# A change to a kernel

A Trainium2 kernel in Tile for eight cores. Each change is traced through the code before it is run; then its result is given, and at the end why.

## The inputs

From the reference program:

~~~python
D_MODEL = 2048
BATCH = 1
SEQ = 512
DEPTH = 1
DIFF_HEADS = 8
DIFF_D = 64
NSA_HEADS = 8
NSA_KV = 2
NSA_GROUP = NSA_HEADS // NSA_KV
NSA_DK = 128
NSA_DV = 128
CMP_LEN = 32
CMP_STRIDE = 16
CMP_HIDDEN = 256
SLC_LEN = 64
SLC_TOPK = 16
WINDOW = 512
N_BUCKETS = 32
MAX_DISTANCE = 128
D_FF = 5632
CONV_W = 3
Q_BLOCK = 128
EPS = 1e-6
NEG = -1e30
FORCE = 1e30
TINY = 1e-30
DIFF_QK = DIFF_HEADS * 2 * DIFF_D
DIFF_V = DIFF_HEADS * 2 * DIFF_D
NSA_Q = NSA_HEADS * NSA_DK
NSA_K = NSA_KV * NSA_DK
NSA_V = NSA_KV * NSA_DV
N_GATES = NSA_HEADS * 3
SPLIT_SIZES = (DIFF_QK, DIFF_QK, DIFF_V, NSA_Q, NSA_K, NSA_V, NSA_K, NSA_V, NSA_K, NSA_V, N_GATES)
IN_COLS = 2 * DIFF_QK + DIFF_V + NSA_Q + 3 * (NSA_K + NSA_V) + N_GATES
MIX_WIDTH = DIFF_HEADS * 2 * DIFF_D + NSA_HEADS * NSA_DV
kernel_name = 'hybrid_diffattn_nsa_convglu_block'
_drawn_inputs = setup_float32
def setup_float32(seed: int = 0) -> dict:
    key = jax.random.key(0)
    ks = jax.random.split(key, 24)
    f32 = jnp.float32
    def nrm(k, shape, scale):
        return jax.random.normal(k, shape, f32) * scale
    def gain(k, shape):
        return 1.0 + 0.05 * jax.random.normal(k, shape, f32)
    return {
        'x': nrm(ks[0], (BATCH, SEQ, D_MODEL), 1.0),
        'pre_mix_norm': gain(ks[1], (DEPTH, D_MODEL)),
        'w_in': nrm(ks[2], (DEPTH, D_MODEL, IN_COLS), D_MODEL ** -0.5),
        'lambda_q1': nrm(ks[3], (DEPTH, DIFF_D), 0.1),
        'lambda_k1': nrm(ks[4], (DEPTH, DIFF_D), 0.1),
        'lambda_q2': nrm(ks[5], (DEPTH, DIFF_D), 0.1),
        'lambda_k2': nrm(ks[6], (DEPTH, DIFF_D), 0.1),
        'diff_subln': gain(ks[7], (DEPTH, 2 * DIFF_D)),
        'cmp_pos_k': nrm(ks[8], (DEPTH, CMP_LEN, NSA_DK), 0.1),
        'cmp_pos_v': nrm(ks[9], (DEPTH, CMP_LEN, NSA_DV), 0.1),
        'cmp_k_w1': nrm(ks[10], (DEPTH, CMP_LEN * NSA_DK, CMP_HIDDEN), (CMP_LEN * NSA_DK) ** -0.5),
        'cmp_k_w2': nrm(ks[11], (DEPTH, CMP_HIDDEN, NSA_DK), CMP_HIDDEN ** -0.5),
        'cmp_v_w1': nrm(ks[12], (DEPTH, CMP_LEN * NSA_DV, CMP_HIDDEN), (CMP_LEN * NSA_DV) ** -0.5),
        'cmp_v_w2': nrm(ks[13], (DEPTH, CMP_HIDDEN, NSA_DV), CMP_HIDDEN ** -0.5),
        'rel_bias': nrm(ks[14], (N_BUCKETS, DIFF_HEADS + NSA_HEADS), 0.5),
        'w_out': nrm(ks[15], (DEPTH, MIX_WIDTH, D_MODEL), MIX_WIDTH ** -0.5),
        'post_mix_norm': gain(ks[16], (DEPTH, D_MODEL)),
        'pre_ffn_norm': gain(ks[17], (DEPTH, D_MODEL)),
        'w_up': nrm(ks[18], (DEPTH, D_MODEL, 2 * D_FF), D_MODEL ** -0.5),
        'conv_w': nrm(ks[19], (DEPTH, CONV_W, 2 * D_FF), CONV_W ** -0.5),
        'conv_b': nrm(ks[20], (DEPTH, 2 * D_FF), 0.01),
        'w_down': nrm(ks[21], (DEPTH, D_FF, D_MODEL), D_FF ** -0.5),
        'post_ffn_norm': gain(ks[22], (DEPTH, D_MODEL)),
    }
def setup_float32(seed=0):
    import zlib
    import numpy as np
    out = dict(_drawn_inputs(seed))
    spreads = {}
    factors = {'lambda_q2': 8.0, 'cmp_pos_k': 8.0, 'conv_b': 6.92}
    for name, (base, spread) in spreads.items():
        noise = np.random.default_rng([zlib.crc32(name.encode()), seed]).standard_normal(out[name].shape)
        drawn = base * np.exp(spread * noise) if base else spread * noise
        out[name] = __import__('jax').numpy.asarray(drawn.astype(out[name].dtype))
    for name, factor in factors.items():
        out[name] = (out[name] * factor).astype(out[name].dtype)
    return out
def setup_inputs():
    return {k: jnp.asarray(v).astype(jnp.bfloat16) for k, v in setup_float32(0).items()}
~~~

## The kernel

This version passes the check below. Parts that the changes do not touch are left out, as marked.

~~~python
import math
import numpy as np
import ml_dtypes
import concourse.bass as bass
from concourse import mybir
BF = mybir.dt.bfloat16
F32 = mybir.dt.float32
AF = mybir.ActivationFunctionType
OP = mybir.AluOpType
AX = mybir.AxisListType
GROUPS = [list(range(8))]
ALL = ("core_a", "core_b", "hbm")
D = 2048
EPS = 1e-6
TINY = 1e-30
NEG = -1e30
# ... lines 17 to 41 left out
def kernel(tc, ins, outs):
# ... lines 43 to 47 left out
    flip_d = nc.inline_tensor(np.eye(128, dtype=np.float32)[::-1].copy().astype(bf16), name="flip_c")
# ... lines 49 to 53 left out
    def ag(dst, src, pattern, stream):
        with tc.collective(replica_groups=GROUPS, shared_outs=[dst], sems=1, stream=stream) as cc:
            (recv,) = cc.sems
            inc = cc.remote_dma_broadcast_einops(dst, src, remote_sem=recv, repeat=pattern)
            cc.wait_inc(recv, inc, acquire=[dst])
    from contextlib import ExitStack
    es = ExitStack()
    with es:
        per = es.enter_context(tc.sbuf_pool(name="per", bufs=1))
        psa = es.enter_context(tc.psum_pool(name="psa", bufs=4))
        psb = es.enter_context(tc.psum_pool(name="psb", bufs=4))
        dram = es.enter_context(tc.tile_pool(name="dram", bufs=1, space=bass.MemoryType.DRAM))
        def bank_a(shape, dt=F32):
            return psa.tile(shape, dt, name="a", tag="a")
        def bank_b(shape, dt=F32):
            return psb.tile(shape, dt, name="b", tag="b")
# ... lines 70 to 74 left out
        ident = per.tile([128, 128], BF, name="ident")
# ... lines 76 to 78 left out
        cmask = per.tile([128, 4, 31], F32, name="cmask")
# ... lines 80 to 83 left out
        xres = per.tile([128, 4, 256], BF, name="xres")
# ... lines 85 to 89 left out
        nqT = per.tile([128, 512], BF, name="nqT")
        dv = per.tile([128, 4, 128], BF, name="dv")
        gates = per.tile([128, 4, 3], F32, name="gates")
        kvx = per.tile([128, 8, 576], BF, name="kvx")
        own = per.tile([128, 4, 576], BF, name="own")
        w2 = per.tile([128, 2, 2, 128], BF, name="w2")
        bt = [per.tile([128, 512], F32, name="bt%d" % h) for h in range(2)]
        vs = per.tile([128, 4, 128], BF, name="vs")
        vw = per.tile([128, 4, 128], BF, name="vw")
        kcT = per.tile([128, 31], BF, name="kcT")
        vc = per.tile([31, 128], BF, name="vc")
        pcT = per.tile([32, 4, 128], BF, name="pcT")
# ... lines 102 to 105 left out
        gcol = per.tile([128, 18], F32, name="gcol")
        convc = per.tile([128, 4, 12], F32, name="convc")
        neglam = per.tile([128, 1], F32, name="neglam")
        coef = per.tile([128, 4, 4], F32, name="coef")
        posT = per.tile([128, 2, 2, 16], F32, name="posT")
        hid = per.tile([128, 2, 2, 31], BF, name="hid")
        with tc.sbuf_pool(name="p1", bufs=1) as p1:
# ... lines 113 to 134 left out
            nc.sync.dma_start(out=ident[:], in_=ident_d[:, :])
# ... lines 136 to 139 left out
            def load_w(dst, c0, n, k0, k1, src0):
                nc.sync.dma_start(
                    out=dst[:, k0:k1, c0:c0 + n],
                    in_=w_in[0, k0 * 128:k1 * 128, bass.ds(src0, n)].rearrange("(k p) c -> p k c", p=128))
# ... lines 144 to 151 left out
            nc.vector.memset(tabs[32:33, :], NEG)
            nc.gpsimd.dma_start(out=tabs[0:32, 0:1], in_=ins["rel_bias"][:, bass.ds(gpid, 1)])
            nc.gpsimd.dma_start(out=tabs[0:32, 1:2], in_=ins["rel_bias"][:, bass.ds(gpid + 8, 1)])
# ... lines 155 to 159 left out
            nc.gpsimd.dma_start(out=cmask[:], in_=cmask_d[:, :, :])
# ... lines 161 to 163 left out
            tp = bank_b([128, 18], BF)
            nc.tensor.transpose(tp[:, 0:17], grow[:], ident[0:17, 0:17])
            nc.vector.tensor_copy(gcol[:, 0:17], tp[:, 0:17])
            nc.vector.tensor_scalar(out=gcol[:, 17:18], in0=gcol[:, 16:17], scalar1=1.0 - LAM_INIT, scalar2=None, op0=OP.mult)
            for t in range(4):
                for kb in range(4):
                    tp = bank_b([128, 4, 128], BF)
                    for j in range(4):
                        k = kb * 4 + j
                        nc.tensor.transpose(tp[:, j, :], xr[t][:, k * 128:(k + 1) * 128], ident[:])
                    if (t * 4 + kb) % 5 in (0, 2, 4):
                        nc.vector.tensor_tensor(
                            out=xT[:, kb * 4:kb * 4 + 4, t * 128:(t + 1) * 128], in0=tp[:],
                            in1=gcol[:, kb * 4:kb * 4 + 4].unsqueeze(2).broadcast_to([128, 4, 128]), op=OP.mult)
                    else:
                        for j in range(4):
                            k = kb * 4 + j
                            last_ev = nc.scalar.activation(xT[:, k, t * 128:(t + 1) * 128], tp[:, j, :], AF.Copy, scale=gcol[:, k:k + 1])
            acc = [bank_a([128, 512]) for _ in range(4)]
# ... lines 183 to 187 left out
            for h0, hn in ((0, 512), (512, 128)):
                tp = bank_b([2, 512])
                nc.tensor.matmul(tp[:, 0:hn], tabs[:], onehot[:, h0:h0 + hn], start=True, stop=True)
                nc.vector.tensor_copy(rrow[:, h0:h0 + hn], tp[:, 0:hn])
            nc.sync.dma_start(out=rdram[:], in_=rrow[:])
            for h in range(2):
                src = rdram[h:h + 1, :]
                hk = bass.AP(src.tensor, src.offset, [[1, 128], [1, 512]])
# ... lines 196 to 204 left out
            nc.sync.dma_start(out=xres[:], in_=x[0, :, bass.ds(pid * 256, 256)].rearrange("(t p) c -> p t c", p=128))
            fg = pid * 704
            fu = pid * 704 + 5632
            for (dst, n0, src) in ((crow[:, 0:3, :], 3, ins["conv_w"][0]), (crow[:, 3:4, :], 1, ins["conv_b"])):
                nc.sync.dma_start(out=dst[0:5], in_=src[:, bass.ds(fg, 640)].rearrange("j (i p) -> i j p", p=128))
                nc.sync.dma_start(out=dst[5:6, :, 0:64], in_=src[:, bass.ds(fg + 640, 64)].rearrange("j (i p) -> i j p", p=64))
                nc.sync.dma_start(out=dst[5:6, :, 64:128], in_=src[:, bass.ds(fu + 640, 64)].rearrange("j (i p) -> i j p", p=64))
                nc.sync.dma_start(out=dst[6:11], in_=src[:, bass.ds(fu, 640)].rearrange("j (i p) -> i j p", p=128))
            for i, nm in enumerate(("lambda_q1", "lambda_k1", "lambda_q2", "lambda_k2")):
                nc.sync.dma_start(out=lamv[:, i, :], in_=ins[nm][0:1, :].broadcast_to([128, 64]))
            nc.sync.dma_start(out=w2[:, 0, :, :], in_=ins["cmp_k_w2"][0].rearrange("(h p) c -> p h c", p=128))
            nc.sync.dma_start(out=w2[:, 1, :, :], in_=ins["cmp_v_w2"][0].rearrange("(h p) c -> p h c", p=128))
            nc.sync.dma_start(out=g1b[:], in_=ins["post_mix_norm"][0:1, :].broadcast_to([128, 256]))
            nc.sync.dma_start(out=g2b[:], in_=ins["pre_ffn_norm"][0:1, :].broadcast_to([128, 256]))
            nc.sync.dma_start(out=g3b[:], in_=ins["post_ffn_norm"][0:1, :].broadcast_to([128, 256]))
            for k0 in range(0, 16, 4):
                nc.sync.dma_start(out=wout[:, k0:k0 + 4, :], in_=ins["w_out"][0, k0 * 128:(k0 + 4) * 128, :].rearrange("(k p) c -> p k c", p=128))
            wup = ins["w_up"][0]
            for k in range(16):
                rows = slice(k * 128, (k + 1) * 128)
                nc.sync.dma_start(out=wu[:, k, 0:704], in_=wup[rows, bass.ds(fg, 704)])
                nc.sync.dma_start(out=wu[:, k, 704:768], in_=wup[rows, bass.ds(fu + 640, 64)])
                nc.sync.dma_start(out=wu[:, k, 768:1408], in_=wup[rows, bass.ds(fu, 640)])
            pass1(8, 16)
            with tc.issue_after(last_ev.ins):
                for t in range(4):
                    nc.scalar.activation(scr[:], xr[t][:], AF.Square, accum_out=ssx[:, t:t + 1])
            nc.vector.tensor_scalar(out=rs[:], in0=ssx[:], scalar1=1.0 / D, scalar2=EPS, op0=OP.mult, op1=OP.add)
            nc.gpsimd.tensor_tensor(out=rs[:], in0=rs[:], in1=mhalf[:], op=OP.pow)
            nc.vector.tensor_scalar(out=rsh[:], in0=rs[:], scalar1=0.5, scalar2=None, op0=OP.mult)
            rp = bank_b([128, 512])
            for t in range(4):
                nc.vector.tensor_scalar(out=dgf[:, t, :], in0=identf[:], scalar1=rs[:, t:t + 1], scalar2=None, op0=OP.mult)
                nc.tensor.matmul(rp[:, t * 128:(t + 1) * 128], onesf[:], dgf[:, t, :], start=True, stop=True)
            nc.vector.tensor_copy(rsb[:], rp[:])
            nc.vector.tensor_tensor(out=lamp[:], in0=lamv[:, 0:4:2, :], in1=lamv[:, 1:4:2, :], op=OP.mult)
            nc.vector.tensor_reduce(out=lams[:], in_=lamp[:], axis=AX.X, op=OP.add)
            tp = bank_b([128, 64], BF)
            nc.tensor.transpose(tp[:], prow[:], ident[0:64, 0:64])
            nc.vector.tensor_copy(posT[:], tp[:].rearrange("p (a b l) -> p a b l", a=2, b=2))
            tp = bank_b([128, 4, 12], BF)
            for j in range(4):
                nc.tensor.transpose(tp[:, j, 0:11], crow[:, j, :], ident[0:11, 0:11])
            nc.vector.tensor_copy(convc[:, :, 0:11], tp[:, :, 0:11])
            vpid = nc.vector.partition_id()
            kvsel = (vpid // 2) % 2
            nc.vector.tensor_copy(w1s[:], w1[:, bass.ds(kvsel, 1), :, :].rearrange("p a l h -> p (a l) h"))
            nc.vector.tensor_copy(pos_sel[:], posT[:].rearrange("p a b l -> p (a b) l")[:, bass.ds(vpid % 4, 1), :].rearrange("p a l -> p (a l)"))
            nc.vector.tensor_tensor(out=cmpT[:], in0=acc[0][:], in1=rsb[:], op=OP.mult)
            c3 = cmpT[:].rearrange("p (c l) -> p c l", l=16)
            nc.vector.tensor_tensor(
                out=blk[:], in0=c3[:, bass.ds(vpid % 2, 31), :],
                in1=pos_sel[:].unsqueeze(1).broadcast_to([128, 31, 16]), op=OP.add)
            nc.vector.tensor_tensor(out=exch[:, 0:512], in0=acc[1][:], in1=rsb[:], op=OP.mult)
            nc.vector.scalar_tensor_tensor(out=dqT[:], in0=acc[2][:], scalar=0.125, in1=rsb[:], op0=OP.mult, op1=OP.mult)
            nc.vector.tensor_tensor(out=dkT[:], in0=acc[3][:], in1=rsb[:], op=OP.mult)
            nqp = bank_a([128, 512])
            dvp = [bank_a([128, 2, 132]) for _ in range(2)]
            for k in range(16):
                nc.tensor.matmul(nqp[:], wB[:, k, 0:128], xT[:, k, :], start=k == 0, stop=k == 15)
            hp = bank_b([128, 2, 32])
            for h in range(2):
                for l in range(16):
                    nc.tensor.matmul(hp[:, h, 0:31], w1s[:, l, h * 128:(h + 1) * 128], blk[:, :, l], start=l == 0, stop=l == 15)
            nc.vector.tensor_copy(exch[:, 512:574].rearrange("p (h c) -> p h c", h=2), hp[:, :, 0:31])
            ag(kvx[:], exch[:], "R p f -> S p R f", "kv")
            for t in range(4):
                for k in range(16):
                    nc.tensor.matmul(dvp[t // 2][:, t % 2, 0:131], xT[:, k, t * 128:(t + 1) * 128], wB[:, k, 128:259],
                                     start=k == 0, stop=k == 15)
            for h in range(2):
                tp = bank_b([128, 512])
                nc.tensor.matmul(tp[:], flip[:], hank[h][:], start=True, stop=True)
                nc.vector.tensor_copy(bt[h][:], tp[:])
            nc.vector.scalar_tensor_tensor(out=nqT[:], in0=nqp[:], scalar=128.0 ** -0.5, in1=rsb[:], op0=OP.mult, op1=OP.mult)
            for t in range(4):
                nc.scalar.activation(dv[:, t, :], dvp[t // 2][:, t % 2, 0:128], AF.Copy, scale=rs[:, t:t + 1])
                nc.scalar.activation(gates[:, t, :], dvp[t // 2][:, t % 2, 128:131], AF.Tanh, scale=rsh[:, t:t + 1])
            nc.vector.tensor_scalar(out=gates[:], in0=gates[:], scalar1=0.5, scalar2=0.5, op0=OP.mult, op1=OP.add)
            nc.scalar.activation(lams[:], lams[:], AF.Exp)
            nc.vector.tensor_scalar(out=lams[:, 0:1], in0=lams[:, 0:1], scalar1=LAM_INIT, scalar2=None, op0=OP.add)
            nc.vector.tensor_tensor(out=neglam[:], in0=lams[:, 1:2], in1=lams[:, 0:1], op=OP.subtract)
            nc.vector.memset(coef[:, :, 0:1], 1.0)
            nc.vector.tensor_copy(coef[:, :, 1:2], neglam[:].unsqueeze(1).broadcast_to([128, 4, 1]))
            nc.vector.tensor_copy(coef[:, :, 2:4], gates[:, :, 1:3])
        p2 = es.enter_context(tc.sbuf_pool(name="p2", bufs=1, reuse_waits="tile"))
        at = es.enter_context(tc.sbuf_pool(name="at", bufs=2, reuse_waits="tile"))
        wd = p2.tile([128, 8, 5, 256], BF, name="wd")
        wdr = p2.tile([128, 8, 256], BF, name="wdr")
        h2T = p2.tile([128, 16, 514], BF, name="h2T")
        x2 = p2.tile([128, 4, 256], F32, name="x2")
        nc.vector.memset(h2T[:, :, 0:2], 0.0)
        wdn = ins["w_down"][0]
# ... lines 298 to 417 stand in the diff
                for R in range(8):
# ... lines 419 to 425 stand in the diff
            nc.scalar.activation(sc[:], y[:], AF.Square, accum_out=st[:, 0:1])
            nc.vector.tensor_tensor(out=yg[:], in0=y[:], in1=g1b[:], op=OP.mult)
            nc.vector.tensor_tensor_reduce(out=sc2[:], in0=xres[:, t, :], in1=yg[:], scale=2.0, scalar=0.0,
# ... lines 429 to 444 stand in the diff
            h2l = at.tile([128, 2, 128], BF, name="h2l")
            nc.vector.tensor_copy(h2l[:], tp[:])
            ag(h2T[:, :, 2 + t * 128:2 + (t + 1) * 128], h2l[:], "R p j f -> S p (R j) f", "h%d" % (t % 2))
        actA = [None] * 4
        def up_proj(t):
            rhs = slice(t * 128, t * 128 + 130)
            act = at.tile([128, 6, 128], BF, name="act", bufs=2)
            def conv(idx):
                u = bank_a([128, 130])
                for k in range(16):
                    nc.tensor.matmul(u[:], wu[:, k, idx * 128:(idx + 1) * 128], h2T[:, k, rhs], start=k == 0, stop=k == 15)
                cv = at.tile([128, 128], F32, name="cv", bufs=4)
                nc.scalar.activation(cv[:], u[:, 2:130], AF.Identity, bias=convc[:, 3, idx:idx + 1], scale=convc[:, 2, idx:idx + 1])
                nc.vector.scalar_tensor_tensor(out=cv[:], in0=u[:, 1:129], scalar=convc[:, 1, idx:idx + 1], in1=cv[:], op0=OP.mult, op1=OP.add)
                nc.vector.scalar_tensor_tensor(out=cv[:], in0=u[:, 0:128], scalar=convc[:, 0, idx:idx + 1], in1=cv[:], op0=OP.mult, op1=OP.add)
                return cv
            for i in range(5):
                cg = conv(i)
                ge = at.tile([128, 128], BF, name="ge")
                nc.scalar.activation(ge[:], cg[:], AF.Gelu_apprx_tanh)
                cu = conv(6 + i)
                nc.vector.tensor_tensor(out=act[:, i, :], in0=ge[:], in1=cu[:], op=OP.mult)
            cm = conv(5)
            ge = at.tile([128, 128], BF, name="ge")
            nc.scalar.activation(ge[64:128, :], cm[0:64, :], AF.Gelu_apprx_tanh)
            nc.vector.tensor_tensor(out=act[64:128, 5, :], in0=ge[64:128, :], in1=cm[64:128, :], op=OP.mult)
            nc.vector.memset(act[0:64, 5, :], 0.0)
            actA[t] = p2.tile([128, 8, 6, 128], BF, name="actA", tag="actA", bufs=2)
            ag(actA[t][:], act[:], "R p i f -> S p R i f", "act%d" % (t % 2))
        def down_proj(t):
            y = bank_b([128, 256])
            n = 0
            for R in range(8):
                for i in range(5):
                    nc.tensor.matmul(y[:], actA[t][:, R, i, :], wd[:, R, i, :], start=n == 0, stop=False)
                    n += 1
            for R in range(8):
                nc.tensor.matmul(y[:], actA[t][64:128, R, 5, :], wdr[64:128, R, :], start=False, stop=R == 7)
            st = at.tile([128, 4], F32, name="st3")
            yg = at.tile([128, 256], F32, name="yg3", tag="yg")
            sc = at.tile([128, 256], BF, name="sc")
            nc.vector.memset(st[:, 1:4], 0.0)
            nc.scalar.activation(sc[:], y[:], AF.Square, accum_out=st[:, 0:1])
            nc.vector.tensor_tensor(out=yg[:], in0=y[:], in1=g3b[:], op=OP.mult)
            stB = p2.tile([128, 8, 4], F32, name="stB", tag="stB", bufs=2)
            ag(stB[:], st[:], "R p f -> S p R f", "st%d" % (t % 2))
            tot = at.tile([128, 2], F32, name="tot3")
            nc.vector.tensor_reduce(out=tot[:, 0:1], in_=stB[:, :, 0], axis=AX.X, op=OP.add)
            rstd(tot[:, 1:2], tot[:, 0:1])
            fo = at.tile([128, 256], BF, name="fo")
            nc.vector.scalar_tensor_tensor(out=fo[:], in0=yg[:], scalar=tot[:, 1:2], in1=x2[:, t, :], op0=OP.mult, op1=OP.add)
# ... lines 496 to 514 stand in the diff
~~~

## The check

Each version is built for the chip and then run in the instruction-level simulator with its race detector on. The run must end, and the outputs must be finite and agree with the reference within bounds. A version can fail by a data race, a semaphore race, a deadlock, NaN or inf, wrong values, a read of memory that it has not written, or a refusal by the build. The simulator fills memory that was never written with NaN and refuses most reads of bytes that still belong to an earlier tile. Tile gives a tile its slot at its first write; tiles of one tag take their slots in the order in which the code first writes them, while other ready work may be reordered; a deadlock over slots is found when the kernel is built.

## Change 1, to the kernel above

~~~diff
--- before.py
+++ after.py
@@ -298,120 +298,143 @@
         for R in range(8):
             nc.sync.dma_start(out=wd[:, R, :, :], in_=wdn[R * 704:R * 704 + 640, :].rearrange("(i p) c -> p i c", p=128))
         nc.sync.dma_start(out=wdr[64:128, :, :], in_=wdn.rearrange("(r q) c -> q r c", q=704)[640:704])
+        kslT = own[:, 0, 0:512]
+        kwnT = own[:, 2, 0:512]
+        mixA = [p2.tile([128, 8, 2, 128], BF, name="mixA", tag="mixA%d" % (t % 2)) for t in range(4)]
+        stA = [p2.tile([128, 8, 4], F32, name="stA%d" % t) for t in range(4)]
         vgrp = nc.vector.partition_id() // 4
-        nc.vector.tensor_copy(own[:], kvx[:, bass.ds(vgrp * 4, 4), :])
-        for (src, dst) in ((1, vs), (3, vw)):
-            tp = bank_b([128, 4, 128], BF)
-            for t in range(4):
-                nc.tensor.transpose(tp[:, t, :], own[:, src, t * 128:(t + 1) * 128], ident[:])
-            nc.scalar.copy(dst[:], tp[:])
         hpre = p2.tile([128, 2, 62], F32, name="hpre")
-        nc.vector.tensor_tensor(out=hpre[:], in0=own[:, 0:4:2, 512:574], in1=own[:, 1:4:2, 512:574], op=OP.add)
-        nc.scalar.activation(hid[:].rearrange("p a h c -> p a (h c)"), hpre[:], AF.Gelu_apprx_tanh)
-        cp = bank_b([128, 32])
-        for h in range(2):
-            nc.tensor.matmul(cp[:, 0:31], w2[:, 0, h, :], hid[:, 0, h, :], start=h == 0, stop=h == 1)
-        nc.vector.tensor_copy(kcT[:], cp[:, 0:31])
-        cp = bank_b([31, 128])
-        for h in range(2):
-            nc.tensor.matmul(cp[:], hid[:, 1, h, :], w2[:, 1, h, :], start=h == 0, stop=h == 1)
-        nc.vector.tensor_copy(vc[:], cp[:])
         lc = p2.tile([128, 4, 31], F32, name="lc")
         cneg = p2.tile([128, 4, 31], F32, name="cneg")
         pc = p2.tile([128, 4, 32], BF, name="pc")
         cst = p2.tile([128, 3, 4], F32, name="cst")
-        nc.vector.tensor_scalar(out=cneg[:], in0=cmask[:], scalar1=1.0, scalar2=-NEG, op0=OP.subtract, op1=OP.mult)
-        lp = bank_b([128, 4, 32])
-        for t in range(4):
-            nc.tensor.matmul(lp[:, t, 0:31], nqT[:, t * 128:(t + 1) * 128], kcT[:], start=True, stop=True)
-        nc.vector.tensor_tensor(out=lc[:], in0=lp[:, :, 0:31], in1=cneg[:], op=OP.add)
-        nc.vector.tensor_reduce(out=cst[:, 0, :], in_=lc[:], axis=AX.X, op=OP.max)
-        nc.vector.tensor_tensor(out=lc[:], in0=lc[:], in1=cst[:, 0, :].unsqueeze(2).broadcast_to([128, 4, 31]), op=OP.subtract)
-        nc.scalar.activation(lc[:], lc[:], AF.Exp)
-        nc.vector.tensor_tensor(out=lc[:], in0=lc[:], in1=cmask[:], op=OP.mult)
-        nc.vector.tensor_reduce(out=cst[:, 1, :], in_=lc[:], axis=AX.X, op=OP.add)
-        nc.vector.tensor_scalar(out=cst[:, 1, :], in0=cst[:, 1, :], scalar1=TINY, scalar2=None, op0=OP.max)
-        nc.vector.reciprocal(out=cst[:, 1, :], in_=cst[:, 1, :])
-        nc.vector.tensor_tensor(out=cst[:, 2, :], in0=cst[:, 1, :], in1=gates[:, :, 0], op=OP.mult)
-        nc.vector.tensor_tensor(out=pc[:, :, 0:31], in0=lc[:], in1=cst[:, 2, :].unsqueeze(2).broadcast_to([128, 4, 31]), op=OP.mult)
-        tp = bank_b([32, 4, 128], BF)
-        for t in range(4):
-            nc.tensor.transpose(tp[0:31, t, :], pc[:, t, 0:31], ident[:])
-        nc.vector.tensor_copy(pcT[0:31], tp[0:31])
-        kslT = own[:, 0, 0:512]
-        kwnT = own[:, 2, 0:512]
-        mixA = [p2.tile([128, 8, 2, 128], BF, name="mixA", tag="mixA%d" % (t % 2)) for t in range(4)]
-        stA = [p2.tile([128, 8, 4], F32, name="stA%d" % t) for t in range(4)]
-        def attention(t):
+        def kv_prep():
+            nc.vector.tensor_copy(own[:], kvx[:, bass.ds(vgrp * 4, 4), :])
+            for (src, dst) in ((1, vs), (3, vw)):
+                tp = bank_b([128, 4, 128], BF)
+                for t in range(4):
+                    nc.tensor.transpose(tp[:, t, :], own[:, src, t * 128:(t + 1) * 128], ident[:])
+                nc.scalar.copy(dst[:], tp[:])
+        def cmp_kv():
+            nc.vector.tensor_tensor(out=hpre[:], in0=own[:, 0:4:2, 512:574], in1=own[:, 1:4:2, 512:574], op=OP.add)
+            nc.scalar.activation(hid[:].rearrange("p a h c -> p a (h c)"), hpre[:], AF.Gelu_apprx_tanh)
+            cp = bank_b([128, 32])
+            for h in range(2):
+                nc.tensor.matmul(cp[:, 0:31], w2[:, 0, h, :], hid[:, 0, h, :], start=h == 0, stop=h == 1)
+            nc.vector.tensor_copy(kcT[:], cp[:, 0:31])
+            cp = bank_b([31, 128])
+            for h in range(2):
+                nc.tensor.matmul(cp[:], hid[:, 1, h, :], w2[:, 1, h, :], start=h == 0, stop=h == 1)
+            nc.vector.tensor_copy(vc[:], cp[:])
+        def cmp_att():
+            nc.vector.tensor_scalar(out=cneg[:], in0=cmask[:], scalar1=1.0, scalar2=-NEG, op0=OP.subtract, op1=OP.mult)
+            lp = bank_b([128, 4, 32])
+            for t in range(4):
+                nc.tensor.matmul(lp[:, t, 0:31], nqT[:, t * 128:(t + 1) * 128], kcT[:], start=True, stop=True)
+            nc.vector.tensor_tensor(out=lc[:], in0=lp[:, :, 0:31], in1=cneg[:], op=OP.add)
+            nc.vector.tensor_reduce(out=cst[:, 0, :], in_=lc[:], axis=AX.X, op=OP.max)
+            nc.vector.tensor_tensor(out=lc[:], in0=lc[:], in1=cst[:, 0, :].unsqueeze(2).broadcast_to([128, 4, 31]), op=OP.subtract)
+            nc.scalar.activation(lc[:], lc[:], AF.Exp)
+            nc.vector.tensor_tensor(out=lc[:], in0=lc[:], in1=cmask[:], op=OP.mult)
+            nc.vector.tensor_reduce(out=cst[:, 1, :], in_=lc[:], axis=AX.X, op=OP.add)
+            nc.vector.tensor_scalar(out=cst[:, 1, :], in0=cst[:, 1, :], scalar1=TINY, scalar2=None, op0=OP.max)
+            nc.vector.reciprocal(out=cst[:, 1, :], in_=cst[:, 1, :])
+            nc.vector.tensor_tensor(out=cst[:, 2, :], in0=cst[:, 1, :], in1=gates[:, :, 0], op=OP.mult)
+            nc.vector.tensor_tensor(out=pc[:, :, 0:31], in0=lc[:], in1=cst[:, 2, :].unsqueeze(2).broadcast_to([128, 4, 31]), op=OP.mult)
+            tp = bank_b([32, 4, 128], BF)
+            for t in range(4):
+                nc.tensor.transpose(tp[0:31, t, :], pc[:, t, 0:31], ident[:])
+            nc.vector.tensor_copy(pcT[0:31], tp[0:31])
+        att = [dict() for _ in range(4)]
+        def scores(t, h):
             nk = (t + 1) * 128
             qs = slice(t * 128, (t + 1) * 128)
-            mix = at.tile([128, 2, 128], BF, name="mix")
-            lsum = at.tile([128, 4], F32, name="lsum")
-            nmx = at.tile([128, 4], F32, name="nmx")
-            cc = at.tile([128, 4], F32, name="cc")
-            ps = [at.tile([128, 512], BF, name="p%d" % m, bufs=2) for m in range(4)]
-            dg = [at.tile([128, 128], BF, name="dg%d" % m, bufs=2) for m in range(4)]
+            A = att[t]
+            if h == 0:
+                A["mix"] = at.tile([128, 2, 128], BF, name="mix", bufs=4)
+            lsum = at.tile([128, 2], F32, name="lsum%d" % h)
+            nmx = at.tile([128, 2], F32, name="nmx%d" % h)
+            cc = at.tile([128, 2], F32, name="cc%d" % h)
+            A["ps%d" % h] = ps = [at.tile([128, 512], BF, name="p%d" % m, bufs=2) for m in (2 * h, 2 * h + 1)]
+            A["dg%d" % h] = dg = [at.tile([128, 128], BF, name="dg%d" % m, bufs=2) for m in (2 * h, 2 * h + 1)]
             sps = []
-            for m in range(4):
+            for i in range(2):
                 sp = bank_a([128, 512])
                 sps.append(sp)
-                if m < 2:
-                    rows = slice(m * 64, m * 64 + 64)
+                if h == 0:
+                    rows = slice(i * 64, i * 64 + 64)
                     nc.tensor.matmul(sp[:, 0:nk], dqT[rows, qs], dkT[rows, 0:nk], start=True, stop=True)
                 else:
-                    nc.tensor.matmul(sp[:, 0:nk], nqT[:, qs], (kslT if m == 2 else kwnT)[:, 0:nk], start=True, stop=True)
-            for m in range(4):
-                sn = at.tile([128, 512], F32, name="sn", bufs=2)
-                nc.vector.tensor_tensor_reduce(out=sn[:, 0:nk], in0=sps[m][:, 0:nk], in1=bt[m // 2][:, 384 - t * 128:512],
-                                               scale=-1.0, scalar=3.0e38, op0=OP.add, op1=OP.min, accum_out=nmx[:, m:m + 1])
-                nc.scalar.activation(ps[m][:, 0:nk], sn[:, 0:nk], AF.Exp, bias=nmx[:, m:m + 1], scale=-1.0,
-                                     accum_out=lsum[:, m:m + 1])
-            for h in range(2):
-                hs = slice(2 * h, 2 * h + 2)
-                nc.vector.tensor_scalar(out=cc[:, hs], in0=lsum[:, hs], scalar1=TINY, scalar2=None, op0=OP.max)
-                nc.vector.reciprocal(out=cc[:, hs], in_=cc[:, hs])
-                nc.vector.tensor_tensor(out=cc[:, hs], in0=cc[:, hs], in1=coef[:, t, hs], op=OP.mult)
-                for m in (2 * h, 2 * h + 1):
-                    nc.vector.tensor_scalar(out=dg[m][:], in0=ident[:], scalar1=cc[:, m:m + 1], scalar2=None, op0=OP.mult)
-            def ptrans(ms):
-                pp = bank_b([128, 4, 128])
-                for kb in range(t + 1):
-                    for i, m in enumerate(ms):
-                        nc.tensor.matmul(pp[:, kb, :], ps[m][:, kb * 128:(kb + 1) * 128], dg[m][:],
-                                         start=i == 0, stop=i == len(ms) - 1)
-                pt = at.tile([128, 4, 128], BF, name="pt", bufs=3)
+                    nc.tensor.matmul(sp[:, 0:nk], nqT[:, qs], (kslT, kwnT)[i][:, 0:nk], start=True, stop=True)
+            for i in range(2):
+                sn = at.tile([128, 512], F32, name="sn", bufs=3)
+                nc.vector.tensor_tensor_reduce(out=sn[:, 0:nk], in0=sps[i][:, 0:nk], in1=bt[h][:, 384 - t * 128:512],
+                                               scale=-1.0, scalar=3.0e38, op0=OP.add, op1=OP.min, accum_out=nmx[:, i:i + 1])
+                nc.scalar.activation(ps[i][:, 0:nk], sn[:, 0:nk], AF.Exp, bias=nmx[:, i:i + 1], scale=-1.0,
+                                     accum_out=lsum[:, i:i + 1])
+            A["fin%d" % h] = (lsum, cc)
+        def weights(t, h):
+            A = att[t]
+            lsum, cc = A["fin%d" % h]
+            dg = A["dg%d" % h]
+            nc.vector.tensor_scalar(out=cc[:], in0=lsum[:], scalar1=TINY, scalar2=None, op0=OP.max)
+            nc.vector.reciprocal(out=cc[:], in_=cc[:])
+            nc.vector.tensor_tensor(out=cc[:], in0=cc[:], in1=coef[:, t, 2 * h:2 * h + 2], op=OP.mult)
+            for i in range(2):
+                nc.vector.tensor_scalar(out=dg[i][:], in0=ident[:], scalar1=cc[:, i:i + 1], scalar2=None, op0=OP.mult)
+        def ptrans(t, srcs, eng):
+            pp = bank_b([128, 4, 128])
+            for kb in range(t + 1):
+                for i, (p, d) in enumerate(srcs):
+                    nc.tensor.matmul(pp[:, kb, :], p[:, kb * 128:(kb + 1) * 128], d[:], start=i == 0, stop=i == len(srcs) - 1)
+            pt = at.tile([128, 4, 128], BF, name="pt", bufs=3)
+            if eng == "act":
                 nc.scalar.copy(pt[:, 0:t + 1, :], pp[:, 0:t + 1, :])
-                return pt
-            ptd = ptrans((0, 1))
+            else:
+                nc.vector.tensor_copy(pt[:, 0:t + 1, :], pp[:, 0:t + 1, :])
+            return pt
+        def diff_tr(t):
+            A = att[t]
+            A["ptd"] = ptrans(t, list(zip(A["ps0"], A["dg0"])), "dve")
+        def diff_pv(t):
+            A = att[t]
             od = bank_b([128, 128])
             for kb in range(t + 1):
-                nc.tensor.matmul(od[:], ptd[:, kb, :], dv[:, kb, :], start=kb == 0, stop=kb == t)
-            ods = at.tile([128, 128], BF, name="ods")
+                nc.tensor.matmul(od[:], A["ptd"][:, kb, :], dv[:, kb, :], start=kb == 0, stop=kb == t)
+            A["ods"] = ods = at.tile([128, 128], BF, name="ods")
             osq = at.tile([128, 128], BF, name="osq")
             sso = at.tile([128, 2], F32, name="sso")
             nc.scalar.activation(osq[:], od[:], AF.Square, accum_out=sso[:, 0:1])
             nc.vector.tensor_copy(ods[:], od[:])
             nc.vector.tensor_scalar(out=sso[:, 1:2], in0=sso[:, 0:1], scalar1=1.0 / 128, scalar2=EPS, op0=OP.mult, op1=OP.add)
             nc.gpsimd.tensor_tensor(out=sso[:, 1:2], in0=sso[:, 1:2], in1=mhalf[:, 0:1], op=OP.pow)
+            A["sso"] = sso
+        def diff_out(t):
+            A = att[t]
             dgo = at.tile([128, 128], BF, name="dgo")
-            nc.vector.tensor_scalar(out=dgo[:], in0=ident[:], scalar1=sso[:, 1:2], scalar2=None, op0=OP.mult)
-            pts = ptrans((2,))
-            ptw = ptrans((3,))
+            nc.vector.tensor_scalar(out=dgo[:], in0=ident[:], scalar1=A["sso"][:, 1:2], scalar2=None, op0=OP.mult)
+            odt = bank_b([128, 128])
+            nc.tensor.matmul(odt[:], A["ods"][:], dgo[:], start=True, stop=True)
+            nc.scalar.activation(A["mix"][:, 0, :], odt[:], AF.Copy, scale=gcol[:, 17:18])
+        def nsa_tr(t):
+            A = att[t]
+            A["pts"] = ptrans(t, [(A["ps1"][0], A["dg1"][0])], "act")
+            A["ptw"] = ptrans(t, [(A["ps1"][1], A["dg1"][1])], "dve")
+        def nsa_pv(t):
+            A = att[t]
             on = bank_b([128, 128])
+            nc.tensor.matmul(on[:], vc[:], pcT[0:31, t, :], start=True, stop=False)
             for kb in range(t + 1):
-                nc.tensor.matmul(on[:], vs[:, kb, :], pts[:, kb, :], start=kb == 0, stop=False)
+                nc.tensor.matmul(on[:], vs[:, kb, :], A["pts"][:, kb, :], start=False, stop=False)
             for kb in range(t + 1):
-                nc.tensor.matmul(on[:], vw[:, kb, :], ptw[:, kb, :], start=False, stop=False)
-            nc.tensor.matmul(on[:], vc[:], pcT[0:31, t, :], start=False, stop=True)
-            nc.scalar.copy(mix[:, 1, :], on[:])
-            odt = bank_b([128, 128])
-            nc.tensor.matmul(odt[:], ods[:], dgo[:], start=True, stop=True)
-            nc.scalar.activation(mix[:, 0, :], odt[:], AF.Copy, scale=gcol[:, 17:18])
-            ag(mixA[t][:], mix[:], "R p j f -> S p R j f", "mix%d" % (t % 2))
+                nc.tensor.matmul(on[:], vw[:, kb, :], A["ptw"][:, kb, :], start=False, stop=kb == t)
+            nc.scalar.copy(A["mix"][:, 1, :], on[:])
+            ag(mixA[t][:], A["mix"][:], "R p j f -> S p R j f", "mix%d" % (t % 2))
         def rstd(dst, src):
             nc.vector.tensor_scalar(out=dst, in0=src, scalar1=1.0 / D, scalar2=EPS, op0=OP.mult, op1=OP.add)
             nc.gpsimd.tensor_tensor(out=dst, in0=dst, in1=mhalf[:, 0:1], op=OP.pow)
-        def out_proj(t):
+        def out_mm(t):
+            A = att[t]
             y = bank_b([128, 256])
             n = 0
             for j in range(2):
@@ -419,7 +442,7 @@
                     nc.tensor.matmul(y[:], mixA[t][:, R, j, :], wout[:, j * 8 + R, :], start=n == 0, stop=n == 15)
                     n += 1
             st = at.tile([128, 4], F32, name="st")
-            yg = at.tile([128, 256], F32, name="yg")
+            A["yg"] = yg = at.tile([128, 256], F32, name="yg", bufs=3)
             sc = at.tile([128, 256], BF, name="sc")
             sc2 = at.tile([128, 256], BF, name="sc2")
             nc.vector.memset(st[:, 3:4], 0.0)
@@ -429,16 +452,20 @@
                                            op0=OP.mult, op1=OP.add, accum_out=st[:, 1:2])
             nc.scalar.activation(sc[:], yg[:], AF.Square, accum_out=st[:, 2:3])
             ag(stA[t][:], st[:], "R p f -> S p R f", "st%d" % (t % 2))
+        def out_norm(t):
+            yg = att[t]["yg"]
             tot = at.tile([128, 4], F32, name="tot")
             r12 = at.tile([128, 2], F32, name="r12")
             nc.vector.tensor_reduce(out=tot[:], in_=stA[t][:].rearrange("p r f -> p f r"), axis=AX.X, op=OP.add)
             rstd(r12[:, 0:1], tot[:, 0:1])
-            nc.vector.scalar_tensor_tensor(out=x2[:, t, :], in0=yg[:], scalar=r12[:, 0:1], in1=xres[:, t, :], op0=OP.mult, op1=OP.add)
             nc.vector.scalar_tensor_tensor(out=tot[:, 3:4], in0=tot[:, 2:3], scalar=r12[:, 0:1], in1=tot[:, 1:2], op0=OP.mult, op1=OP.add)
             nc.vector.scalar_tensor_tensor(out=tot[:, 3:4], in0=tot[:, 3:4], scalar=r12[:, 0:1], in1=ssx[:, t:t + 1], op0=OP.mult, op1=OP.add)
             rstd(r12[:, 1:2], tot[:, 3:4])
-            h2 = at.tile([128, 256], BF, name="h2")
+            nc.vector.scalar_tensor_tensor(out=x2[:, t, :], in0=yg[:], scalar=r12[:, 0:1], in1=xres[:, t, :], op0=OP.mult, op1=OP.add)
+            att[t]["h2"] = h2 = at.tile([128, 256], BF, name="h2")
             nc.vector.scalar_tensor_tensor(out=h2[:], in0=x2[:, t, :], scalar=r12[:, 1:2], in1=g2b[:], op0=OP.mult, op1=OP.mult)
+        def out_send(t):
+            h2 = att[t]["h2"]
             tp = bank_b([128, 2, 128], BF)
             for j in range(2):
                 nc.tensor.transpose(tp[:, j, :], h2[:, j * 128:(j + 1) * 128], ident[:])
@@ -496,19 +523,64 @@
             fin = p2.tile([128, 8, 256], BF, name="fin", tag="fin", bufs=2)
             ag(fin[:], fo[:], "R p f -> S p R f", "fin%d" % (t % 2))
             nc.sync.dma_start(out=out[0, t * 128:(t + 1) * 128, :], in_=fin[:].rearrange("p r f -> p (r f)"))
-        attention(0)
-        attention(1)
-        out_proj(0)
-        attention(2)
-        out_proj(1)
-        attention(3)
-        out_proj(2)
-        out_proj(3)
-        up_proj(0)
-        up_proj(1)
-        down_proj(0)
-        up_proj(2)
-        down_proj(1)
-        up_proj(3)
-        down_proj(2)
-        down_proj(3)
+        E = mybir.EngineType
+        with tc.manual_schedule(engines={E.PE, E.Activation, E.DVE, E.Pool}):
+            scores(0, 0)
+            scores(1, 0)
+            weights(0, 0)
+            diff_tr(0)
+            scores(2, 0)
+            weights(1, 0)
+            diff_pv(0)
+            diff_tr(1)
+            scores(3, 0)
+            weights(2, 0)
+            diff_pv(1)
+            diff_tr(2)
+            diff_out(0)
+            kv_prep()
+            scores(0, 1)
+            cmp_kv()
+            scores(1, 1)
+            cmp_att()
+            weights(0, 1)
+            nsa_tr(0)
+            diff_out(1)
+            nsa_pv(0)
+            scores(2, 1)
+            weights(1, 1)
+            nsa_tr(1)
+            diff_pv(2)
+            nsa_pv(1)
+            scores(3, 1)
+            weights(2, 1)
+            nsa_tr(2)
+            diff_out(2)
+            weights(3, 0)
+            diff_tr(3)
+            nsa_pv(2)
+            out_mm(0)
+            weights(3, 1)
+            diff_pv(3)
+            nsa_tr(3)
+            diff_out(3)
+            nsa_pv(3)
+            out_mm(1)
+            out_norm(0)
+            out_send(0)
+            out_mm(2)
+            out_norm(1)
+            out_send(1)
+            up_proj(0)
+            out_mm(3)
+            out_norm(2)
+            out_send(2)
+            out_norm(3)
+            out_send(3)
+            up_proj(1)
+            down_proj(0)
+            up_proj(2)
+            down_proj(1)
+            up_proj(3)
+            down_proj(2)
+            down_proj(3)
~~~

### Trace

1. Hunks in order.
 - Setup: `kslT`, `kwnT`, `mixA` (tags mixA0/mixA1), `stA` move up. The K/V preparation, compressed K/V and compressed attention become `kv_prep`, `cmp_kv`, `cmp_att` (own, vs, vw, hid, kcT, vc, lc, cst, pc, pcT; tag b).
 - `attention(t)` splits into `scores`, `weights`, `diff_tr`, `diff_pv`, `diff_out`, `nsa_tr`, `nsa_pv`. New tags are lsum0/1, nmx0/1, cc0/1. mix gets bufs=4, sn bufs=3. `on` starts with the `vc` matmul, and some evacuations go to DVE.
 - `out_proj(t)` splits into `out_mm`, `out_norm`, `out_send`. yg gets bufs=3, and the x2 write moves later.
 - The call list becomes a fixed order on PE, Activation, DVE and Pool under `tc.manual_schedule`.

2. Who writes before reads? `scores(0,0)` reads dqT, dkT, bt[0], all written in the earlier block. `scores(0,1)` reads nqT and own[:,0], own[:,2]; `kv_prep()` stands before it. `cmp_kv` reads own[:, :, 512:574], after `kv_prep`. `cmp_att` reads kcT after `cmp_kv`. `nsa_pv(0)` reads vc, pcT and vs, vw, all written above it. `weights(t,h)` follows `scores(t,h)` for all eight pairs, including the late `weights(3,0)` and `weights(3,1)`. `nsa_tr(t)` follows `weights(t,1)` each time. Nothing is read unwritten.

3. Is each mix whole when sent? `diff_out(t)` writes mix[:,0] and `nsa_pv(t)` writes mix[:,1], then sends. The call list has diff_out(0) far before nsa_pv(0), diff_out(1) directly before it and so before nsa_pv(1), diff_out(2) before nsa_pv(2), diff_out(3) directly before nsa_pv(3). Four slots serve four tiles, so none is reused.

4. Slots of p0..p3 (bufs=2). p0/p1: t=0 and t=1 fill both; `diff_tr(0)` reads t=0 before `scores(2,0)`; `diff_tr(1)` precedes `scores(3,0)`. p2/p3: t=0, t=1; `nsa_tr(0)` precedes `scores(2,1)`, `nsa_tr(1)` precedes `scores(3,1)`. lsum0: t=0,1; weights(0,0) frees one before scores(2,0), weights(1,0) before scores(3,0). lsum1: weights(0,1) before scores(2,1), weights(1,1) before scores(3,1). dg0..dg3 are written in `weights` and read in the following transpose, at most two live.

5. Slots of pt (bufs=3), the tightest tag. ptd0 dies in diff_pv(0), ptd1 in diff_pv(1). ptd2 lives from `diff_tr(2)` to `diff_pv(2)`. In between nsa_tr(0) adds two (three live), nsa_pv(0) frees two, nsa_tr(1) adds two (three live). Then diff_pv(2) and nsa_pv(1) free all; nsa_tr(2) adds two, diff_tr(3) a third; nsa_pv(2) and diff_pv(3) free all before nsa_tr(3).
 Could strict rotation hurt? The sixth pt would then take ptd2's slot, so its ACT copy would await diff_pv(2) on PE. PE needs only banks for two pp tiles and `od` to reach that; four b slots exist, and `od` takes the slot of diff_out(1)'s `odt`, whose ACT read stands before nsa_pv(0). No circle in that case either.

6. PSUM tags. Tag a: two tiles per `scores`, read by DVE in the same call; conv tiles are read in `conv`. Tag b: every tile is evacuated in the function that makes it. No b tile is held across a later function.

7. mixA shares one slot per parity, p2 having bufs=1. `nsa_pv(2)` broadcasts into mixA[2] before `out_mm(0)` reads mixA[0]. Is that a deadlock? The broadcast must await the PE reads of `out_mm(0)`. Those matmuls need mixA[0], sent in nsa_pv(0), wout, and a b bank; PE has only nsa_pv(2)'s matmuls before them, and `on` there is evacuated by an ACT copy into a free mix slot. If the send occupies Pool, what queues behind it is diff_pv(3)'s pow, the later pows of `rstd` and later sends; out_mm(0)'s matmuls use none of these. Parity 1: nsa_pv(3)'s send awaits out_mm(1), next on PE, which needs only mix 1. Every core has the same order, so readiness comes everywhere. This closes, unless the wait of `cc.wait_inc` sits on PE ahead of out_mm(0), which no line shows.

8. Remaining attention tiles. ods and sso (bufs=2): diff_pv(0), diff_pv(1), then diff_out(0) and diff_out(1) before diff_pv(2); then one at a time. sn is consumed inside `scores`.

9. The changed accumulation: `on` opens with `vc[:]`, K=31, M=128, start=True, then vs blocks, then vw with stop at kb==t. For t=0 that is 1+1+1 matmuls; for t=3, 1+4+4. The Trainium skill's PSUM page says a first_mm matmul clears bits over the bank times the written quadrants; M=128 writes all four, and no other group shares this bank, so the sums are right. In `ptrans` with two sources each kb group finishes before the next start clears the bits, so nothing open is lost.

10. Engine legality. The new `nc.vector.tensor_copy` from fp32 PSUM to bf16 SBUF is allowed; the PSUM page lets VectorE read PSUM and forbids GpSimd. Pool's pows still touch only sso, tot, r12, rs and mhalf, all in SBUF.

11. Projection order. yg live: out_mm(0), out_mm(1) is two; out_norm(0) frees one before out_mm(2); out_norm(1) before out_mm(3). Two slots suffice, three are asked. `yg3` in down_proj shares tag "yg" without bufs, so default two against three; whether the builder objects is not shown. In out_norm, tot[:,3:4] uses r12[:,0:1] written above, and x2 is written before h2 reads it.

12. `up_proj(0)` reads h2T columns 0:130: two memset, 128 from out_send(0), which precedes. It runs before out_send(2) and out_send(3), which write columns 258:386 and 386:514, disjoint. up_proj(1) reads 128:258, sent by out_send(0) and (1). Later ones follow all sends. actA with two slots: down_proj(0) precedes up_proj(2), down_proj(1) precedes up_proj(3).

13. Streams. mix0 carries t=0 then t=2; st0 carries out_mm(0), out_mm(2), then down_proj(0) and down_proj(2); h0/h1 and act0/act1 keep ascending order. Each stream keeps its order of use.

14. Space: mix +1024 B, sn +2048 B, yg +1024 B per partition; the small statistics tiles double in tags. The total cannot be formed, lines of `per` being left out.

15. Weighing. The riskiest new access is the mixA[2] broadcast into mixA[0]'s slot before its reader in program order; `out_mm(0)` standing next on PE with no need of that send closes it. The leftovers are the tag "yg" with unequal bufs and some 4 KiB of growth, neither shown to fail. The forecast is a pass.

Verdict before the run: it passes the check (chance of passing: 76 in 100).

### Result

The version was refused by the build.

~~~text
AssertionError: In a pool, same tags must have the same bufs, align_bytes and offset, but bufs 2 != 3 or align_bytes 32 != 32 or offset None != None for yg
~~~

## Trying a fix

Step 11 found it. The message's 3 is `bufs=3` of `yg` in `out_mm`; its 2 is the default of pool `at`, taken by `yg3` in `down_proj` under `tag="yg"`. Both alignments are 32 and both offsets None. Giving `yg3` three buffers keeps the change's extra slot.

~~~diff
--- before.py
+++ after.py
@@ -509,5 +509,5 @@
                 nc.tensor.matmul(y[:], actA[t][64:128, R, 5, :], wdr[64:128, R, :], start=False, stop=R == 7)
             st = at.tile([128, 4], F32, name="st3")
-            yg = at.tile([128, 256], F32, name="yg3", tag="yg")
+            yg = at.tile([128, 256], F32, name="yg3", tag="yg", bufs=3)
             sc = at.tile([128, 256], BF, name="sc")
             nc.vector.memset(st[:, 1:4], 0.0)
~~~

Both tiles of tag `yg` now ask for three buffers of one shape, so the assertion is met; no other printed tag has unequal counts. The patch adds no slot beyond the change's own, whose growth in `mix`, `sn` and `yg` is 4096 bytes per partition. The left-out tiles hide the SBUF total, and the refusal may have hidden a deadlock in the fixed engine order around `mixA`. The traced order argues against one, so a pass is more likely. Chance of passing: 77 in 100.

The patched version was refused by the build.

~~~text
ValueError: Not enough space for pool "at" with 36.75 kb per partition, max_allocated=0 in MemoryType.SB. There was 33.59375 kb per partition left
Pool allocated at kernel.py:291
~~~

### A second try, on top of the first

The tag fault is gone; that patch added no bytes, and the refusal it hid now shows. Pool `at` asks for 36.75 kb, or 37632 bytes; 33.59375 kb, or 34400 bytes, are left: 3232 too many. Recounted from the printed tiles, padded to 32 bytes, `at` comes to exactly 37632. The change brought 4288 of them: `sn` 2048, `mix` 1024, `yg` 1024, and 192 from splitting `lsum`, `nmx` and `cc`. Without them it needed 33344, so only 1056 may stay. The repair must free 3232. `sn` and `yg` back at two give 3072, and `mix` at three gives 512 more. These are the change's own extra slots, which its fixed order does not need; the split tags and the schedule stay.

~~~diff
--- before.py
+++ after.py
@@ -352,5 +352,5 @@
             A = att[t]
             if h == 0:
-                A["mix"] = at.tile([128, 2, 128], BF, name="mix", bufs=4)
+                A["mix"] = at.tile([128, 2, 128], BF, name="mix", bufs=3)
             lsum = at.tile([128, 2], F32, name="lsum%d" % h)
             nmx = at.tile([128, 2], F32, name="nmx%d" % h)
@@ -368,5 +368,5 @@
                     nc.tensor.matmul(sp[:, 0:nk], nqT[:, qs], (kslT, kwnT)[i][:, 0:nk], start=True, stop=True)
             for i in range(2):
-                sn = at.tile([128, 512], F32, name="sn", bufs=3)
+                sn = at.tile([128, 512], F32, name="sn", bufs=2)
                 nc.vector.tensor_tensor_reduce(out=sn[:, 0:nk], in0=sps[i][:, 0:nk], in1=bt[h][:, 384 - t * 128:512],
                                                scale=-1.0, scalar=3.0e38, op0=OP.add, op1=OP.min, accum_out=nmx[:, i:i + 1])
@@ -443,5 +443,5 @@
                     n += 1
             st = at.tile([128, 4], F32, name="st")
-            A["yg"] = yg = at.tile([128, 256], F32, name="yg", bufs=3)
+            A["yg"] = yg = at.tile([128, 256], F32, name="yg", bufs=2)
             sc = at.tile([128, 256], BF, name="sc")
             sc2 = at.tile([128, 256], BF, name="sc2")
@@ -509,5 +509,5 @@
                 nc.tensor.matmul(y[:], actA[t][64:128, R, 5, :], wdr[64:128, R, :], start=False, stop=R == 7)
             st = at.tile([128, 4], F32, name="st3")
-            yg = at.tile([128, 256], F32, name="yg3", tag="yg", bufs=3)
+            yg = at.tile([128, 256], F32, name="yg3", tag="yg", bufs=2)
             sc = at.tile([128, 256], BF, name="sc")
             nc.vector.memset(st[:, 1:4], 0.0)
~~~

Pool `at` falls by 3584 bytes to 34048, which leaves 352 of 34400. With fewer slots every reuse still waits only on earlier calls: `diff_out(3)` on the send in `nsa_pv(0)`, `out_mm(2)` on `out_norm(0)`, `out_mm(3)` on `out_norm(1)`, and each third `sn` on an earlier Exp. The space error may still hide a deadlock or race around `mixA` under `tc.manual_schedule`. The traced order speaks against that. Chance of passing: 84 in 100.

The patched version passed the check.

The pass confirms both cures together: equal counts for `yg`, and a pool `at` that fits, with 352 bytes left by the recount. By the recount all three reductions were needed: with any one of them left out, at most 3072 of the 3232 bytes come back. That was not run one by one, and the patched version was not run on a chip. It keeps the split calls and the fixed order, and gives up the third `sn` slot, the third `yg` slot and the fourth `mix` slot.

## Why change 1 failed

The rule that decides the first refusal is that tiles of one tag in one pool share one set of slots, so every `tile()` call of the tag must state or inherit the same count. The rule stands in the message itself. Before the change neither `yg` line named a number, so both took the default of `at` and could not differ.

The second refusal, hidden by the first, has its own rule: a pool needs, per partition, the sum over its tags of the slot count times the padded size of the tag's largest tile, and that sum has to fit in what the pools still open leave. The kernel before the change met it with 1056 bytes to spare, while the change added 4288. A slot beyond what the order of calls needs still costs its full size. Two slots of `yg` and `sn` and three of `mix` serve the fixed order.

On a chip. The build refuses this version, so no program exists and nothing reaches a chip.

The trace in hindsight. Step 11 met the place and let it go: "whether the builder objects is not shown." It assumed that one tag may carry two slot counts. The same step found that "Two slots suffice", so the new argument bought no needed slot.

Step 14 gives mix +1024 B, sn +2048 B and yg +1024 B, which the shapes confirm, and leaves the total open because lines of `per` are left out. That was fair, but step 15 then weighed the growth only as not "shown to fail". The second refusal shows that it does fail, and the patched version passes with most of it taken back.

Step 7 left open whether the wait of `cc.wait_inc` sits on PE. By default it executes nothing and holds no engine; later accesses of the `acquire=` buffer wait, so that doubt closes.

To carry over. When a change adds or alters `bufs=` on one tile, find every other `tile()` call in that pool with the same tag, also under another `name`, and check that its count, stated or inherited, comes to the same number; `align_bytes` and `offset` must agree too. Then count the bytes that the added slots cost, and where the room left is not known, lower the chance for every added slot, whether the order of calls needs it or not.
